# A change to a kernel

A Trainium2 kernel in raw Bass. Each change is traced through the code before it is run; then its result is given, and at the end why.

## The inputs

From the reference program:

~~~python
D_MODEL = 1024
BATCH = 1
SEQ = 256
DEPTH = 2
CHUNK = 64
Q_BLOCK = 128
PLE_DIM = 256
MLA_HEADS = 16
MLA_Q_LORA = D_MODEL // 2
MLA_KV_LORA = D_MODEL // 4
MLA_NOPE = 128
MLA_ROPE = 64
MLA_V = 128
ROPE_THETA = 10000.0
GLA_HEADS = 4
GLA_QK = D_MODEL // 2
GLA_VD = D_MODEL
GLA_DK = GLA_QK // GLA_HEADS
GLA_DV = GLA_VD // GLA_HEADS
GLA_GATE_RANK = 16
GLA_TAU = 16.0
D_FF = 2816
CONV_W = 3
N_MLA = (DEPTH + 1) // 2
N_GLA = DEPTH // 2
DN_ALPHA = (2 * DEPTH) ** 0.25
DN_BETA = (8 * DEPTH) ** -0.25
EPS = 1e-5
NEG_INF = -1e30
N_META = 16
N_A = DEPTH // 2
N_B = DEPTH - N_A
N_HEADS = 8
HEAD_DIM = D_MODEL // N_HEADS
CONV_WIDTH = 3
BLOCK = 128
PAD = (-N_META) % BLOCK
LN_EPS = 1e-5
DEEPNORM_ALPHA = (2 * DEPTH) ** 0.25
DEEPNORM_BETA = (8 * DEPTH) ** -0.25
NEG_INF_2 = -1e30
_drawn_inputs = setup_inputs
def setup_inputs(seed=0):
    out = dict(first_inputs(seed))
    for name, value in second_inputs(seed + 1).items():
        if name != "x":
            out[name + "_2"] = value
    return out
def setup_inputs(seed=0):
    import zlib
    import numpy as np
    out = dict(_drawn_inputs(seed))
    spreads = {}
    factors = {'mla_q_norm': 8.0,
     'mla_kv_norm': 8.0,
     'mla_w_uk': 2.784,
     'gla_b_a': 5.992,
     'gla_o_norm': 33.534,
     'ln1_g': 3.667,
     'ln1_b': 3.928,
     'ln2_g': 3.893,
     'ln2_b': 3.982,
     'ffn_conv_b': 8.0,
     'ple_b_gate': 54.844,
     'f_bias_2': 60.552}
    for name, (base, spread) in spreads.items():
        noise = np.random.default_rng([zlib.crc32(name.encode()), seed]).standard_normal(out[name].shape)
        drawn = base * np.exp(spread * noise) if base else spread * noise
        out[name] = __import__('jax').numpy.asarray(drawn.astype(out[name].dtype))
    for name, factor in factors.items():
        out[name] = (out[name] * factor).astype(out[name].dtype)
    return out
~~~

## The kernel

This version passes the check below. Parts that the changes do not touch are left out, as marked.

~~~python
from contextlib import ExitStack
import numpy as np
import concourse.bass as bass
from concourse import mybir
F32 = mybir.dt.float32
F32R = mybir.dt.float32r
I32 = mybir.dt.int32
ALU = mybir.AluOpType
ACT = mybir.ActivationFunctionType
AX_X = mybir.AxisListType.X
P = 128
D = 1024
KD = D // P
SEQ = 256
META = 16
T = META + SEQ
TOK = slice(META, T)
FF = 2816
NF = FF // P
UNIT = 8 * P
RING = 4
# ... lines 22 to 24 left out
NEG = -1e30
# ... lines 26 to 28 left out
GLA_TAU = 16.0
TWO_PI = 2 * np.pi
MAGIC = 1.5 * 2 ** 23
PHASES = [("mla_in", 7)]
# ... lines 33 to 40 left out
BASE = {}
UNITS = 0
for _name, _n in PHASES:
    BASE[_name] = UNITS
    UNITS += _n
LN = {"mla": 0, "ffn0": 1, "gla": 2, "ffn1": 3, "ffn2": 4, "conv": 5, "ffn3": 6, "ffn4": 7, "att": 8, "ffn5": 9}
X_SPLIT = {}
for _i, _s in enumerate(["init", "ln0", "ln1", "ple0", "ln2", "ln3", "ple1", "ln4", "ln5", "ln6", "ln7", "ln8"]):
    X_SPLIT[_s] = 8 * _i
H_SPLIT = {}
# ... lines 51 to 53 left out
    H_SPLIT[_s] = _c
    _c += _n
CONV_FFNS = (0, 1)
# ... lines 57 to 64 left out
CCOL = {}
# ... lines 66 to 70 left out
    return slice(0, T) if f in (2, 3) else TOK
def build(nc, stream, xT, metaT, pT, pos, params, consts, causal, wa2, out):
    ctx = ExitStack()
    with ctx:
        def sb(name, shape, dt=F32):
            return ctx.enter_context(nc.sbuf_tensor(name, shape, dt))
        def sem(name):
            return ctx.enter_context(nc.semaphore(name))
# ... lines 79 to 83 left out
        a_hi = sb("a_hi", [P, KD, T], F32R)
        a_lo = sb("a_lo", [P, KD, T], F32R)
        b_hi = sb("b_hi", [P, KD, T], F32R)
        b_lo = sb("b_lo", [P, KD, T], F32R)
        h_hi = sb("h_hi", [P, NF, T], F32R)
        h_lo = sb("h_lo", [P, NF, T], F32R)
        work = sb("work", [P, 8192])
        tmp = sb("tmp", [P, 3072])
        mu = sb("mu", [P, T])
        var = sb("var", [P, T])
        acc1 = sb("acc1", [P, T])
        acc2 = sb("acc2", [P, T])
# ... lines 96 to 102 stand in the diff
        def view(buf, at, *dims):
            n = int(np.prod(dims))
            v = buf[:, at:at + n]
            if len(dims) == 2:
                v = v.rearrange("p (a b) -> p a b", a=dims[0])
            return v
        ident = con[:, CCOL["ident"]:CCOL["ident"] + P]
# ... lines 110 to 116 left out
        sq = view(work, 6016, KD, T)
        qn = view(work, 0, 8, SEQ)
        kn = view(work, 2048, 8, SEQ)
        vm = view(work, 4096, 2, 1024)
        qr = view(work, 6144, 4, SEQ)
        c_sq = view(work, 0, 6, SEQ)
        p_raw = view(work, 0, 2, SEQ)
        pp = view(work, 512, 8, SEQ)
# ... lines 125 to 134 left out
        v_sh = view(work, 2176, 3, 1024)
# ... lines 136 to 155 left out
        mask_m = view(tmp, 1024, 384)
# ... lines 157 to 163 stand in the diff
        f_h = view(tmp, 1632, 2, T)
# ... lines 165 to 167 left out
        g_h = view(tmp, 1296, 2, SEQ)
# ... lines 169 to 177 stand in the diff
        unit_done = sem("unit_done")
        in_x, in_meta, in_pos, in_par, in_con, in_p, in_causal, in_wa2, out_done = (
            sem(n) for n in ("in_x", "in_meta", "in_pos", "in_par", "in_con", "in_p", "in_causal", "in_wa2", "out_done"))
        zeroed = sem("zeroed")
        x_hi_ready = sem("x_hi_ready")
        x_split = sem("x_split")
        meta_split = sem("meta_split")
        h_hi_ready = sem("h_hi_ready")
        h_split = sem("h_split")
# ... lines 187 to 189 left out
        y_ready = sem("y_ready")
        sq_ready = sem("sq_ready")
# ... lines 192 to 197 stand in the diff
        x_ready = sem("x_ready")
# ... lines 199 to 216 left out
        scores = sem("scores")
        maxed = sem("maxed")
        exped = sem("exped")
        probs = sem("probs")
        turned = sem("turned")
        turned_sb = sem("turned_sb")
        mixed = sem("mixed")
        gate_tap = sem("gate_tap")
        gate_conv = sem("gate_conv")
        gated = sem("gated")
        up_tap = sem("up_tap")
        h_ready = sem("h_ready")
        p_hi = sem("p_hi")
        p_split = sem("p_split")
        pp_copied = sem("pp_copied")
# ... lines 232 to 274 left out
        def each_unit(eng, phase, body, n=None, first=0):
            n = n or dict(PHASES)[phase]
            base = BASE[phase] + first
            turns = n // RING - (base + n + RING > UNITS)
            if turns < 2:
                turns = 0
            else:
                with eng.Fori(0, turns) as it:
                    for r in range(RING):
                        body(base + RING * it + r, (base + r) % RING, RING * it + r, 2 * it + r // 2, r)
            for i in range(RING * turns, n):
                body(base + i, (base + i) % RING, i, i // 2, i % RING)
# ... lines 287 to 307 left out
        def _(act):
            def hi(u, slot):
                if isinstance(u, int) and u >= UNITS:
                    return
                act.wait_ge(w_landed[slot], (u - slot) * 4 + 16)
                if not (isinstance(u, int) and u < RING):
                    act.wait_ge(unit_done, u - RING + 1)
                nc.scalar.activation(w_hi[:, slot, :], raw[:, slot, :], ACT.Copy).then_inc(w_hi_ready, 1)
# ... lines 316 to 320 left out
            def squares(k, tiles, cols):
# ... lines 322 to 332 stand in the diff
                    if n < KD:
                        act.wait_ge(normed, KD * k + n + 1)
                        nc.scalar.activation(x[:, n, cols], y[:, n, cols], ACT.Identity, scale=pcol("ln_g", KD * k + n),
                                             bias=pcol("ln_b", KD * k + n)).then_inc(x_ready, 1)
                    if n > 0 and k < 9:
# ... lines 338 to 344 stand in the diff
                        act.wait_ge(maxed, a + 1)
                        for b, part in ((0, slice(0, w0)), (1, slice(w0, w0 + w1))):
# ... lines 347 to 400 stand in the diff
                    act.wait_ge(unit_done, u + n + 1)
                    nc.scalar.activation(f_act[:, n % 2, 0:SEQ], ps[:, slot, 0:SEQ], ACT.Sigmoid,
                                         bias=pcol("ple_b", KD * l + n)).then_inc(sig_ready, 1)
                    hi(u + n + RING, slot)
                    act.wait_ge(px_ready, KD * l + n + 1)
                    nc.scalar.activation(b_hi[:, n, TOK], x[:, n, TOK], ACT.Copy).then_inc(x_hi_ready, 1)
            def load_p(l):
# ... lines 408 to 416 stand in the diff
                    hi(u + RING, u % RING)
# ... lines 418 to 433 left out
            nc.scalar.activation(b_hi[:, :, 0:META], x[:, :, 0:META], ACT.Copy).then_inc(meta_split, 1)
# ... lines 435 to 440 stand in the diff
                if n < 6:
                    nc.scalar.activation(c_raw[:, n, :], ps[:, (u + n) % RING, 0:SEQ], ACT.Copy).then_inc(c_copied, 1)
                    nc.scalar.activation(c_sq[:, n, :], ps[:, (u + n) % RING, 0:SEQ], ACT.Square).then_inc(c_copied, 1)
# ... lines 444 to 474 left out
            plain("mla_o", LN["mla"], TOK, 2)
# ... lines 476 to 483 stand in the diff
            act.wait_ge(unit_done, u + 1)
# ... lines 485 to 542 left out
            for t in range(8):
                act.wait_ge(go_h, t + 1)
                nc.scalar.activation(h_hi[:, t, TOK], g_h[:, t % 2, :], ACT.Copy).then_inc(h_hi_ready, 1)
            plain("gla_o", LN["gla"], TOK)
# ... lines 547 to 554 stand in the diff
            for i in range(24):
                u, n = BASE["conv_in"] + i, i // 3
                act.wait_ge(unit_done, u + 1)
# ... lines 558 to 617 left out
        def _(dve):
            def lo(u, slot):
                if isinstance(u, int) and u >= UNITS:
                    return
                dve.wait_ge(w_hi_ready, u + 1)
# ... lines 623 to 629 stand in the diff
                ins[-1].then_inc(dve_step, 1)
                dve.wait_ge(dve_step, steps[0])
            def residual(k, n, bank, cw):
                nc.vector.scalar_tensor_tensor(y[:, n, cw], x[:, n, cw], ALPHA, ps[:, bank, 0:cw.stop - cw.start],
# ... lines 634 to 645 stand in the diff
                    if 0 < n <= KD:
                        dve.wait_ge(dve_step, steps[0] + n)
                        nc.vector.tensor_tensor(y[:, n - 1, cw], y[:, n - 1, cw], var[:, cw], ALU.mult).then_inc(normed, 1)
                    if n >= 3 and k < 9:
                        m = n - 3
                        dve.wait_ge(x_hi_ready, X_SPLIT[split] + m + 1)
                        nc.vector.tensor_tensor(a_lo[:, m, cw], x[:, m, cw], a_hi[:, m, cw].bitcast(F32),
# ... lines 653 to 659 stand in the diff
                        dve.wait_ge(scores, a + 1)
# ... lines 661 to 674 left out
                    if 0 < t <= n_heads:
                        a = first + t - 1
                        at = 4 * (a % 2)
                        dve.wait_ge(exped, 2 * a + 2)
                        link(nc.vector.reciprocal(cols[:, 8 + at:10 + at], cols[:, at + 2:at + 4]))
# ... lines 680 to 689 stand in the diff
                n_cols = cw.stop - cw.start
                conv = f in CONV_FFNS
                base = H_SPLIT[f"ffn{f}"]
                def taps(t, jb, slot, i, dve_count):
# ... lines 694 to 698 left out
                    return nc.vector.scalar_tensor_tensor(t[:, jb, 2:SEQ], ps[:, slot, 0:SEQ - 2],
                                                          par[:, bass.ds(w + i, 1)], t[:, jb, 2:SEQ], ALU.mult, ALU.add)
# ... lines 701 to 710 stand in the diff
                        taps(f_tu, jb, slot, i, f * 2 * NF + i + 1).then_inc(up_conv, 1)
                        dve.wait_ge(gated, f * NF + j + 1)
                        dve.wait_ge(up_conv, f * NF + j + 1)
                        nc.vector.tensor_tensor(f_h[:, jb, 0:n_cols], f_tu[:, jb, 0:n_cols], f_act[:, jb, 0:n_cols],
                                                ALU.mult).then_inc(h_ready, 1)
                    else:
                        dve.wait_ge(unit_done, u + 1)
# ... lines 718 to 740 stand in the diff
                    dve.wait_ge(sig_ready, KD * l + n + 1)
                    link(nc.vector.tensor_tensor(f_act[:, n % 2, 0:SEQ], f_act[:, n % 2, 0:SEQ], pp[:, n, :], ALU.mult))
                    nc.vector.tensor_tensor(x[:, n, TOK], x[:, n, TOK], f_act[:, n % 2, 0:SEQ], ALU.add).then_inc(px_ready, 1)
                    lo_next(u + n)
                    dve.wait_ge(x_hi_ready, X_SPLIT[f"ple{l}"] + n + 1)
                    nc.vector.tensor_tensor(b_lo[:, n, TOK], x[:, n, TOK], b_hi[:, n, TOK].bitcast(F32),
                                            ALU.subtract).then_inc(x_split, 1)
# ... lines 748 to 751 left out
                                      ps[:, 4 + n % 2, P:3 * P].rearrange("p (a b) -> p a b", a=2)).then_inc(vs_copied, 1)
# ... lines 753 to 759 stand in the diff
                for i in range(n_units):
                    u = BASE[phase] + i
                    if i % per == per - 1:
                        dve.wait_ge(unit_done, u + 1)
# ... lines 764 to 776 stand in the diff
            link(nc.vector.tensor_copy(posf, posi))
# ... lines 778 to 815 left out
            dve.wait_ge(c_copied, 13)
# ... lines 817 to 823 stand in the diff
                for i in range(4):
# ... lines 825 to 837 left out
                attention(8 * half, 8, H_SPLIT["mla"] + 8 * half, 8 * half, 128, 256, sm_m, mask_m, True)
# ... lines 839 to 845 stand in the diff
                lo_next(BASE["gla_a"] + i)
# ... lines 847 to 886 left out
            for t in range(8 + 4):
# ... lines 888 to 900 left out
                if 0 <= t - 3 < 8:
                    n = t - 3
                    dve.wait_ge(h_hi_ready, H_SPLIT["gla"] + n + 1)
                    nc.vector.tensor_tensor(h_lo[:, n, TOK], g_h[:, n % 2, :], h_hi[:, n, TOK].bitcast(F32),
                                            ALU.subtract).then_inc(h_split, 1)
# ... lines 906 to 912 stand in the diff
            layer_norm(LN["ffn2"], slice(0, T), "ln4")
# ... lines 914 to 964 left out
        def _(pe):
            def three(dst, wh, wl, xh, xl, first, last):
                nc.tensor.matmul(dst, wh, xh, start=first, stop=False, skip_group_check=True)
                nc.tensor.matmul(dst, wh, xl, start=False, stop=False, skip_group_check=True)
                return nc.tensor.matmul(dst, wl, xh, start=False, stop=last, skip_group_check=True)
            def tile(slot, t):
                return w_hi[:, slot, t * P:(t + 1) * P], w_lo[:, slot, t * P:(t + 1) * P]
            def whole(cw, src_hi, src_lo):
                def body(u, slot, i, j, r):
                    pe.wait_ge(w_lo_ready, u + 1)
                    for k in range(KD):
                        ins = three(ps[:, slot, 0:cw.stop - cw.start], *tile(slot, k), src_hi[:, k, cw], src_lo[:, k, cw],
# ... lines 977 to 986 stand in the diff
                        pe.wait_ge(ready, KD * k + n + 1)
# ... lines 988 to 1076 stand in the diff
                pe.wait_ge(c_copied, 2 * n + 2)
                ins = nc.tensor.matmul(ps[:, 6, at:at + SEQ], ones[:, :], c_sq[:, n, :], start=n in (0, 4), stop=n in (3, 5),
                                       skip_group_check=True)
            ins.then_inc(c_sums, 1)
            pe.wait_ge(c_copied, 13)
            pe.wait_ge(in_con, 16)
# ... lines 1083 to 1088 stand in the diff
                    for q in range(2):
# ... lines 1090 to 1130 left out
                def mla_scores(t, bank):
                    for b, at, width in ((0, 0, P), (1, P, SEQ)):
                        block_q = slice(b * P, (b + 1) * P)
                        dst = ps[:, bank, at:at + width]
                        nc.tensor.matmul(dst, qn[:, t, block_q], kn[:, t, 0:width], start=True, stop=False,
                                         skip_group_check=True)
                        ins = nc.tensor.matmul(dst, qr[:, t // 2, block_q], krm[:, t % 2, 0:width], start=False, stop=True,
                                               skip_group_check=True)
# ... lines 1139 to 1145 stand in the diff
                second = r % 2
                pe.wait_ge(w_lo_ready, u + 1)
                for k in range(8):
                    ins = three(ps[:, (slot - second) % RING, 0:SEQ], *tile(slot, k), h_hi[:, 8 * second + k, TOK],
                                h_lo[:, 8 * second + k, TOK], second == 0 and k == 0, second == 1 and k == 7)
# ... lines 1151 to 1158 stand in the diff
                u = BASE[phase] + i
# ... lines 1160 to 1220 left out
            for bank, src in ((4, g_o), (6, g_osq)):
                for hd in range(4):
                    for v in range(2):
                        ins = nc.tensor.matmul(ps[:, bank + hd // 2, (hd % 2) * 256:(hd % 2 + 1) * 256], ones[:, :],
# ... lines 1225 to 1240 stand in the diff
                    pe.wait_ge(vs_copied, 2 * (n - 1))
# ... lines 1242 to 1250 left out
            u = BASE["kv_f"]
# ... lines 1252 to 1260 stand in the diff
                                       start=True, stop=True, skip_group_check=True)
# ... lines 1262 to 1271 left out
                return ins
# ... lines 1273 to 1282 stand in the diff
def _units(tiles):
# ... lines 1284 to 1295 left out
    for half in (slice(0, 8), slice(8, 16)):
# ... lines 1297 to 1310 left out
        up = i["ffn_w_up"][l]
# ... lines 1312 to 1368 left out
    first = np.where(np.arange(META + P)[None, :] <= META + q, 0.0, NEG)
# ... lines 1370 to 1397 left out
~~~

## The check

Each version is built for the chip and then run in the instruction-level simulator with its race detector on. The run must end, and the outputs must be finite and agree with the reference within bounds. A version can fail by a data race, a semaphore race, a deadlock, NaN or inf, wrong values, a read of memory that it has not written, or a refusal by the build. The simulator fills memory that was never written with NaN and refuses most reads of bytes that still belong to an earlier tile. The race detector takes semaphore waits and drains, with what follows from them, as order. Queue order serves between TensorE's matmuls and transposes, except in the row-tile case below; on another engine it does not order a compute instruction's write after an earlier compute instruction's read, whatever the distance. It also counts as data races, when nothing orders them, two engines on one PSUM bank and 32-partition quadrant, reads included; two matmuls from different row tiles of one tiling mode into one bank and quadrant; and two Pool instructions in which different Q7 cores both read or both write the same 16 partitions, the cores being counted from each operand's start partition. A wait on an engine's compute instruction covers its earlier compute instructions. Most reads of SBUF or PSUM bytes last written under another tensor's name are refused, padding included.

## Change 1, to the kernel above

~~~diff
--- before.py
+++ after.py
@@ -96,7 +96,9 @@
         par = sb("par", [P, NPAR])
         con = sb("con", [P, NCON])
         ones = sb("ones", [P, P])
-        cols = sb("cols", [P, 64])
+        cols = sb("cols", [P, 60])
+        ones1 = sb("ones1", [1, 1])
+        idle = sb("idle", [1, 1])
         icol = sb("icol", [P, 4], I32)
         ps = ctx.enter_context(nc.psum_tensor("ps", [P, 8, 512], F32))
         yf = y[:, :, :].rearrange("p k t -> p (k t)")
@@ -157,7 +159,7 @@
         posf = view(tmp, 1408, SEQ)
         posi = view(tmp, 1664, SEQ).bitcast(I32)
         sm_m = view(tmp, 1408, 2, 384)
-        pt_m = view(tmp, 2176, 384)
+        pt_m = view(tmp, 2176, 2, 384)
         f_tg = view(tmp, 0, 2, T)
         f_tu = view(tmp, 544, 2, T)
         f_act = view(tmp, 1088, 2, T)
@@ -169,9 +171,9 @@
         vT = view(tmp, 0, 2, T)
         mask_a = view(tmp, 544, 416)
         sm_a = view(tmp, 960, 2, 416)
-        pt_a = view(tmp, 1792, 384)
-        ptm_a = view(tmp, 2176, SEQ)
-        cq_col = view(tmp, 2432, 2, 8)
+        pt_a = view(tmp, 1792, 2, 384)
+        ptm_a = view(tmp, 2560, 2, SEQ)
+        cq_col = view(cols, 44, 2, 8)
         w_landed = [sem(f"w_landed{i}") for i in range(RING)]
         w_hi_ready = sem("w_hi_ready")
         w_lo_ready = sem("w_lo_ready")
@@ -192,6 +194,8 @@
         sums_ready = sem("sums_ready")
         stats_ready = sem("stats_ready")
         mean_ready = sem("mean_ready")
+        meansq_ready = sem("meansq_ready")
+        down_tile = sem("down_tile")
         var_ready = sem("var_ready")
         std_ready = sem("std_ready")
         normed = sem("normed")
@@ -322,11 +326,16 @@
                 for n in tiles:
                     act.wait_ge(y_ready, KD * k + n + 1)
                     nc.scalar.activation(sq[:, n, cols], y[:, n, cols], ACT.Square).then_inc(sq_ready, 1)
+            def warm(func):
+                nc.scalar.activation(idle[0:1, 0:1], ones1[0:1, 0:1], func)
+            def hold():
+                nc.scalar.activation(idle[0:1, 0:1], ones1[0:1, 0:1], ACT.Copy)
             def layer_norm(k, cols):
                 n_cols = cols.stop - cols.start
+                warm(ACT.Sqrt)
                 act.wait_ge(stats_ready, k + 1)
+                nc.scalar.activation(var[:, cols], ps[:, 6, 0:n_cols], ACT.Square, scale=1.0 / D).then_inc(meansq_ready, 1)
                 nc.scalar.activation(mu[:, cols], ps[:, 6, 0:n_cols], ACT.Copy, scale=1.0 / D).then_inc(mean_ready, 1)
-                nc.scalar.activation(var[:, cols], ps[:, 6, 0:n_cols], ACT.Square, scale=1.0 / D).then_inc(mean_ready, 1)
                 act.wait_ge(var_ready, k + 1)
                 nc.scalar.activation(var[:, cols], var[:, cols], ACT.Sqrt).then_inc(std_ready, 1)
                 for n in range(KD + 1):
@@ -338,7 +347,7 @@
                         act.wait_ge(x_ready, KD * k + n)
                         nc.scalar.activation(a_hi[:, n - 1, cols], x[:, n - 1, cols], ACT.Copy).then_inc(x_hi_ready, 1)
             def attention(first, n_heads, h_base, w0, w1, sm, pt, ptm):
-                for t in range(n_heads + 1):
+                for t in range(n_heads + 2):
                     if t < n_heads:
                         a = first + t
                         at = 4 * (a % 2)
@@ -347,54 +356,65 @@
                             nc.scalar.activation(sm[:, a % 2, part], sm[:, a % 2, part], ACT.Exp,
                                                  bias=cols[:, at + b:at + b + 1],
                                                  accum_out=cols[:, at + 2 + b:at + 3 + b]).then_inc(exped, 1)
-                    if t > 0:
+                    if 0 < t <= n_heads:
                         a = first + t - 1
                         act.wait_ge(turned, a + 1)
-                        nc.scalar.activation(pt[:, :], ps[:, 6, 0:384], ACT.Copy).then_inc(turned_sb, 1)
+                        if a - first >= 2:
+                            act.wait_ge(mixed, a - 1)
+                        nc.scalar.activation(pt[:, a % 2, :], ps[:, 6 + a % 2, 0:384], ACT.Copy).then_inc(turned_sb, 1)
                         if ptm is not None:
-                            nc.scalar.activation(ptm[0:META, :], ps[0:META, 7, 256:512], ACT.Copy).then_inc(turned_sb, 1)
+                            nc.scalar.activation(ptm[0:META, a % 2, :], ps[0:META, 2 + a % 2, 0:SEQ],
+                                                 ACT.Copy).then_inc(turned_sb, 1)
+                    if t >= 2:
+                        a = first + t - 2
                         act.wait_ge(mixed, a + 1)
-                        nc.scalar.activation(h_hi[:, h_base + t - 1, TOK], ps[:, 7, 0:SEQ], ACT.Copy).then_inc(h_hi_ready, 1)
+                        nc.scalar.activation(h_hi[:, h_base + t - 2, TOK], ps[:, a % 2, 0:SEQ], ACT.Copy).then_inc(h_hi_ready, 1)
             def ffn(f):
                 cw = ffn_cols(f)
                 n_cols = cw.stop - cw.start
                 conv = f in CONV_FFNS
                 def up(u, slot, i, j, r):
                     jb = r // 2
-                    hi(u + RING, slot)
                     if conv:
+                        act.wait_ge(unit_done, u + 1)
+                        hold()
                         tap, done = ((f_tg, gate_tap), (f_tu, up_tap))[r % 2]
                         nc.scalar.activation(tap[:, jb, 0:n_cols], ps[:, slot, 0:n_cols], ACT.Identity,
                                              scale=par[:, bass.ds(COL["conv_w"] + (3 * f + 2) * 2 * NF + i, 1)],
                                              bias=par[:, bass.ds(COL["conv_b"] + f * 2 * NF + i, 1)]).then_inc(done, 1)
+                        hi(u + RING, slot)
                         if r % 2 == 0:
                             act.wait_ge(gate_conv, f * NF + j + 1)
                             nc.scalar.activation(f_act[:, jb, 0:n_cols], f_tg[:, jb, 0:n_cols],
                                                  ACT.Gelu_apprx_tanh).then_inc(gated, 1)
-                    elif r % 2 == 0:
-                        nc.scalar.activation(f_act[:, jb, 0:n_cols], ps[:, slot, 0:n_cols], ACT.Silu).then_inc(gated, 1)
+                    else:
+                        hi(u + RING, slot)
+                        if r % 2 == 0:
+                            nc.scalar.activation(f_act[:, jb, 0:n_cols], ps[:, slot, 0:n_cols], ACT.Silu).then_inc(gated, 1)
                     if r % 2 == 1:
                         act.wait_ge(h_ready, f * NF + j + 1)
-                        nc.scalar.activation(cols[0:1, 60:61], par[0:1, 0:1], ACT.Copy)
+                        hold()
                         nc.scalar.activation(h_hi[:, bass.ds(j, 1), cw], f_h[:, jb:jb + 1, 0:n_cols],
                                              ACT.Copy).then_inc(h_hi_ready, 1)
                 def down(u, slot, i, j, r):
                     hi(u + RING, slot)
+                warm(ACT.Gelu_apprx_tanh if conv else ACT.Silu)
                 each_unit(act, f"up{f}", up)
-                each_unit(act, f"down{f}", down, 11)
-                squares(LN[f"ffn{f}"], range(4), cw)
-                each_unit(act, f"down{f}", down, 11, 11)
-                squares(LN[f"ffn{f}"], range(4, 8), cw)
+                if conv:
+                    split_p(f)
+                for half in range(2):
+                    last = BASE[f"down{f}"] + 11 * half + 10
+                    each_unit(act, f"down{f}", down, 10, 11 * half)
+                    squares(LN[f"ffn{f}"], range(4 * half, 4 * half + 4), cw)
+                    hi(last + RING, last % RING)
+            def projected(l, i):
+                u = BASE[f"proj{l}"] + i
+                act.wait_ge(unit_done, u + 1)
+                for b in range(2):
+                    two = pp[:, 4 * i + 2 * b:4 * i + 2 * b + 2, :].rearrange("p a b -> p (a b)")
+                    nc.scalar.activation(two, ps[:, 4 + b, :], ACT.Copy).then_inc(pp_copied, 1)
+                hi(u + RING, u % RING)
             def embedding(l):
-                u = BASE[f"proj{l}"]
-                for i in range(2):
-                    slot = (u + i) % RING
-                    act.wait_ge(unit_done, u + i + 1)
-                    nc.scalar.activation(pp[:, 4 * i:4 * i + 2, :].rearrange("p a b -> p (a b)"), ps[:, slot, :],
-                                         ACT.Copy).then_inc(pp_copied, 1)
-                    nc.scalar.activation(pp[:, 4 * i + 2:4 * i + 4, :].rearrange("p a b -> p (a b)"), ps[:, 4 + i, :],
-                                         ACT.Copy).then_inc(pp_copied, 1)
-                    hi(u + i + RING, slot)
                 u = BASE[f"gate{l}"]
                 for n in range(KD):
                     slot = (u + n) % RING
@@ -408,9 +428,8 @@
                 act.dma_start(p_raw, pT[l].rearrange("(k p) t -> p k t", p=P)).then_inc(in_p, 16)
             def split_p(l):
                 act.wait_ge(in_p, 16 * (l + 1))
-                act.wait_ge(unit_done, BASE[f"proj{l}"])
                 for n in range(2):
-                    nc.scalar.activation(h_hi[:, n, TOK], p_raw[:, n, :], ACT.Copy).then_inc(p_hi, 1)
+                    nc.scalar.activation(b_hi[:, n, TOK], p_raw[:, n, :], ACT.Copy).then_inc(p_hi, 1)
             def plain(phase, k, cw, per=1):
                 for i in range(dict(PHASES)[phase]):
                     u = BASE[phase] + i
@@ -435,6 +454,7 @@
             act.wait_ge(rope_arg, 1)
             nc.scalar.activation(sinT, sinT, ACT.Sin).then_inc(rope_tab, 1)
             nc.scalar.activation(cosT, cosT, ACT.Sin).then_inc(rope_tab, 1)
+            act.wait_ge(zeroed, 2)
             u = BASE["mla_in"]
             for n in range(7):
                 act.wait_ge(unit_done, u + n + 1)
@@ -476,8 +496,9 @@
             layer_norm(LN["mla"], TOK)
             load_p(0)
             ffn(0)
-            split_p(0)
+            projected(0, 0)
             layer_norm(LN["ffn0"], TOK)
+            projected(0, 1)
             embedding(0)
             act.dma_start(g_wa2[0:32, :], wa2).then_inc(in_wa2, 16)
             u = BASE["gla_a"]
@@ -547,8 +568,9 @@
             layer_norm(LN["gla"], TOK)
             load_p(1)
             ffn(1)
-            split_p(1)
+            projected(1, 0)
             layer_norm(LN["ffn1"], TOK)
+            projected(1, 1)
             embedding(1)
             ffn(2)
             layer_norm(LN["ffn2"], slice(0, T))
@@ -623,7 +645,7 @@
                 nc.vector.tensor_tensor(w_lo[:, slot, :], raw[:, slot, :], w_hi[:, slot, :].bitcast(F32),
                                         ALU.subtract).then_inc(w_lo_ready, 1)
             def lo_next(u):
-                lo(u + RING - 1, (u + RING - 1) % RING)
+                lo(u + RING, u % RING)
             steps = [0]
             def link(*ins):
                 steps[0] += 1
@@ -634,12 +656,13 @@
                                                ALU.mult, ALU.add).then_inc(y_ready, 1)
             def layer_norm(k, cw, split):
                 n_cols = cw.stop - cw.start
-                dve.wait_ge(mean_ready, 2 * k + 2)
+                dve.wait_ge(meansq_ready, k + 1)
                 link(nc.vector.scalar_tensor_tensor(var[:, cw], ps[:, 7, 0:n_cols], 1.0 / D, var[:, cw],
                                                     ALU.mult, ALU.subtract))
                 nc.vector.tensor_scalar(var[:, cw], var[:, cw], 0.0, EPS, ALU.max, ALU.add).then_inc(var_ready, 1)
                 dve.wait_ge(std_ready, k + 1)
                 link(nc.vector.reciprocal(var[:, cw], var[:, cw]))
+                dve.wait_ge(mean_ready, k + 1)
                 for n in range(KD + 3):
                     if n < KD:
                         nc.vector.tensor_tensor(y[:, n, cw], y[:, n, cw], mu[:, cw], ALU.subtract).then_inc(dve_step, 1)
@@ -653,7 +676,7 @@
                                                 ALU.subtract).then_inc(x_split, 1)
                 steps[0] += KD
             def attention(first, n_heads, h_base, h_tile, w0, w1, sm, mask, mla):
-                for t in range(n_heads + 2):
+                for t in range(n_heads + 3):
                     if t < n_heads:
                         a = first + t
                         at, bank = 4 * (a % 2), 4 + a % 2
@@ -680,10 +703,10 @@
                         nc.vector.tensor_scalar(sm[:, a % 2, 0:w0], sm[:, a % 2, 0:w0], cols[:, 8 + at:9 + at], None, ALU.mult)
                         nc.vector.tensor_scalar(sm[:, a % 2, w0:w0 + w1], sm[:, a % 2, w0:w0 + w1],
                                                 cols[:, 9 + at:10 + at], None, ALU.mult).then_inc(probs, 1)
-                    if t >= 2:
-                        n = h_tile + t - 2
-                        dve.wait_ge(h_hi_ready, h_base + t - 1)
-                        nc.vector.tensor_tensor(h_lo[:, n, TOK], ps[:, 7, 0:SEQ], h_hi[:, n, TOK].bitcast(F32),
+                    if t >= 3:
+                        n = h_tile + t - 3
+                        dve.wait_ge(h_hi_ready, h_base + t - 2)
+                        nc.vector.tensor_tensor(h_lo[:, n, TOK], ps[:, (first + t - 3) % 2, 0:SEQ], h_hi[:, n, TOK].bitcast(F32),
                                                 ALU.subtract).then_inc(h_split, 1)
             def ffn(f):
                 cw = ffn_cols(f)
@@ -701,10 +724,10 @@
                 def up(u, slot, i, j, r):
                     jb = r // 2
                     if r % 2 == 0:
-                        lo(u + RING - 1, (slot + RING - 1) % RING)
                         if conv:
                             dve.wait_ge(gate_tap, f * NF + j + 1)
                             taps(f_tg, jb, slot, i, f * 2 * NF + i + 1).then_inc(gate_conv, 1)
+                        lo(u + RING, slot)
                         return
                     if conv:
                         dve.wait_ge(up_tap, f * NF + j + 1)
@@ -718,23 +741,27 @@
                         dve.wait_ge(gated, f * NF + j + 1)
                         nc.vector.scalar_tensor_tensor(f_h[:, jb, 0:n_cols], ps[:, slot, 0:n_cols], 0.5,
                                                        f_act[:, jb, 0:n_cols], ALU.mult, ALU.mult).then_inc(h_ready, 1)
-                    lo(u + RING - 1, (slot + RING - 1) % RING)
+                    lo(u + RING, slot)
                     dve.wait_ge(h_hi_ready, base + j + 1)
                     nc.vector.tensor_tensor(h_lo[:, bass.ds(j, 1), cw], f_h[:, jb:jb + 1, 0:n_cols],
                                             h_hi[:, bass.ds(j, 1), cw].bitcast(F32), ALU.subtract).then_inc(h_split, 1)
                 def down(u, slot, i, j, r):
-                    lo(u + RING - 1, (slot + RING - 1) % RING)
+                    lo(u + RING, slot)
                 each_unit(dve, f"up{f}", up)
-                each_unit(dve, f"down{f}", down, 11)
+                if conv:
+                    split_p(f)
                 for half in range(2):
-                    dve.wait_ge(unit_done, BASE[f"down{f}"] + 11 * (half + 1))
+                    last = BASE[f"down{f}"] + 11 * half + 10
+                    each_unit(dve, f"down{f}", down, 10, 11 * half)
                     for n in range(4):
-                        residual(LN[f"ffn{f}"], 4 * half + n, (4 if half == 0 else 0) + n, cw)
-                    if half == 0:
-                        each_unit(dve, f"down{f}", down, 11, 11)
+                        if n < 3:
+                            dve.wait_ge(down_tile, 6 * f + 3 * half + n + 1)
+                        else:
+                            dve.wait_ge(unit_done, last + 1)
+                        residual(LN[f"ffn{f}"], 4 * half + n, 4 * (1 - half) + n, cw)
+                    lo_next(last)
             def embedding(l):
-                for i in range(2):
-                    lo_next(BASE[f"proj{l}"] + i)
+                lo_next(BASE[f"proj{l}"] + 1)
                 dve.wait_ge(pp_copied, 4 * (l + 1))
                 u = BASE[f"gate{l}"]
                 for n in range(KD):
@@ -753,7 +780,7 @@
             def split_p(l):
                 for n in range(2):
                     dve.wait_ge(p_hi, 2 * l + n + 1)
-                    nc.vector.tensor_tensor(h_lo[:, n, TOK], p_raw[:, n, :], h_hi[:, n, TOK].bitcast(F32),
+                    nc.vector.tensor_tensor(b_lo[:, n, TOK], p_raw[:, n, :], b_hi[:, n, TOK].bitcast(F32),
                                             ALU.subtract).then_inc(p_split, 1)
             def plain(phase, k, cw, per=1):
                 n_units = dict(PHASES)[phase]
@@ -764,13 +791,14 @@
                         residual(k, i // per, (u - per + 1) % RING, cw)
                     lo_next(u)
             nc.vector.memset(ones[:, :], 1.0).then_inc(zeroed, 1)
+            nc.vector.memset(ones1[:, :], 1.0).then_inc(zeroed, 1)
             nc.vector.memset(krm.rearrange("p a b -> p (a b)"), 0.0).then_inc(zeroed, 1)
             dve.wait_ge(in_x, 16 * KD)
             for n in range(KD):
                 dve.wait_ge(x_hi_ready, n + 1)
                 nc.vector.tensor_tensor(a_lo[:, n, TOK], x[:, n, TOK], a_hi[:, n, TOK].bitcast(F32),
                                         ALU.subtract).then_inc(x_split, 1)
-            for u in range(RING - 1):
+            for u in range(RING):
                 lo(u, u)
             dve.wait_ge(in_con, 16)
             dve.wait_ge(in_pos, 48)
@@ -817,7 +845,7 @@
             dve.wait_ge(c_split, 6)
             nc.vector.tensor_tensor(kr_raw, kr_raw, cosT, ALU.mult)
             link(nc.vector.tensor_tensor(qr_t[:, 0, :], ps[:, 7, 0:SEQ], sinT, ALU.mult))
-            dve.wait_ge(zeroed, 2)
+            dve.wait_ge(zeroed, 3)
             nc.vector.tensor_tensor(krm[0:64, 0, :], kr_raw[0:64, :], qr_t[0:64, 0, :], ALU.add).then_inc(kr_ready, 1)
             nc.vector.tensor_tensor(krm[64:P, 1, :], kr_raw[64:P, :], qr_t[64:P, 0, :], ALU.add).then_inc(kr_ready, 1)
             for half in range(2):
@@ -839,7 +867,7 @@
             plain("mla_o", LN["mla"], TOK, 2)
             layer_norm(LN["mla"], TOK, "ln0")
             ffn(0)
-            split_p(0)
+            lo_next(BASE["proj0"])
             layer_norm(LN["ffn0"], TOK, "ln1")
             embedding(0)
             for i in range(5):
@@ -906,7 +934,7 @@
             plain("gla_o", LN["gla"], TOK)
             layer_norm(LN["gla"], TOK, "ln2")
             ffn(1)
-            split_p(1)
+            lo_next(BASE["proj1"])
             layer_norm(LN["ffn1"], TOK, "ln3")
             embedding(1)
             ffn(2)
@@ -977,10 +1005,23 @@
                                     k == 0, k == KD - 1)
                     ins.then_inc(unit_done, 1)
                 return body
+            def opening(phase, cw, src_hi, src_lo, x_count, n_units=3):
+                base = BASE[phase]
+                pe.wait_ge(w_lo_ready, base + n_units)
+                for k in range(KD):
+                    pe.wait_ge(x_split, x_count + k + 1)
+                    for u in range(base, base + n_units):
+                        ins = three(ps[:, u % RING, 0:cw.stop - cw.start], *tile(u % RING, k), src_hi[:, k, cw],
+                                    src_lo[:, k, cw], k == 0, k == KD - 1)
+                        if k == KD - 1:
+                            ins.then_inc(unit_done, 1)
+            def stream_product(phase, cw, src_hi, src_lo, x_stage, n_units=3):
+                opening(phase, cw, src_hi, src_lo, X_SPLIT[x_stage], n_units)
+                each_unit(pe, phase, whole(cw, src_hi, src_lo), dict(PHASES)[phase] - n_units, n_units)
             def stats(k, cw, pooled):
                 n_cols = cw.stop - cw.start
                 pe.wait_ge(sums_ready, 2 * k + 2)
-                for bank, acc, src, ready in ((6, acc1, y, y_ready), (7, acc2, sq, sq_ready)):
+                for bank, acc in ((6, acc1), (7, acc2)):
                     nc.tensor.matmul(ps[:, bank, 0:n_cols], ones[:, :], acc[:, cw], start=True, stop=False, skip_group_check=True)
                 for n in range(pooled, KD):
                     for bank, src, ready in ((6, y, y_ready), (7, sq, sq_ready)):
@@ -988,89 +1029,89 @@
                         ins = nc.tensor.matmul(ps[:, bank, 0:n_cols], ones[:, :], src[:, n, cw], start=False,
                                                stop=n == KD - 1, skip_group_check=True)
                 ins.then_inc(stats_ready, 1)
-            def ffn(f, src_hi, src_lo, x_count):
+            def ffn(f, src_hi, src_lo, x_stage):
                 cw = ffn_cols(f)
                 n_cols = cw.stop - cw.start
                 base = H_SPLIT[f"ffn{f}"]
-                pe.wait_ge(x_split, x_count)
-                each_unit(pe, f"up{f}", whole(cw, src_hi, src_lo))
+                stream_product(f"up{f}", cw, src_hi, src_lo, x_stage)
                 for half in range(2):
+                    bank = 4 * (1 - half)
                     def down(u, slot, i, j, r):
                         pe.wait_ge(w_lo_ready, u + 1)
                         if half == 0:
-                            pe.wait_ge(h_split, base + 2 * i + 2)
+                            pe.wait_ge(h_split, base + 2 * i + 4)
                         for kk in range(2):
-                            k = bass.ds(2 * i + kk, 1)
+                            k = bass.ds(2 * i + 2 + kk, 1)
                             for q in range(4):
-                                dst = ps[:, 4 * (1 - half) + q:4 * (1 - half) + q + 1, 0:n_cols]
-                                ins = three(dst, *tile(slot, 4 * kk + q), h_hi[:, k, cw], h_lo[:, k, cw], False, False)
-                        ins.then_inc(unit_done, 1)
-                    def down_first(u, slot, i):
-                        pe.wait_ge(w_lo_ready, u + 1)
-                        pe.wait_ge(h_split, base + (2 if half == 0 else NF))
-                        for kk in range(2):
-                            for q in range(4):
-                                ins = three(ps[:, 4 * (1 - half) + q, 0:n_cols], *tile(slot, 4 * kk + q),
-                                            h_hi[:, kk, cw], h_lo[:, kk, cw], kk == 0, False)
+                                ins = three(ps[:, bank + q:bank + q + 1, 0:n_cols], *tile(slot, 4 * kk + q),
+                                            h_hi[:, k, cw], h_lo[:, k, cw], False, False)
                         ins.then_inc(unit_done, 1)
                     u = BASE[f"down{f}"] + 11 * half
-                    down_first(u, u % RING, 0)
-                    each_unit(pe, f"down{f}", lambda u, s, i, j, r: down(u, s, i + 1, j, r), 10, 11 * half + 1)
-                stats(LN[f"ffn{f}"], cw, 4)
-            def embedding(l, x_count):
+                    pe.wait_ge(w_lo_ready, u + 1)
+                    pe.wait_ge(h_split, base + (2 if half == 0 else NF))
+                    for kk in range(2):
+                        for q in range(4):
+                            ins = three(ps[:, bank + q, 0:n_cols], *tile(u % RING, 4 * kk + q), h_hi[:, kk, cw],
+                                        h_lo[:, kk, cw], kk == 0, False)
+                    ins.then_inc(unit_done, 1)
+                    each_unit(pe, f"down{f}", down, 9, 11 * half + 1)
+                    u += 10
+                    pe.wait_ge(w_lo_ready, u + 1)
+                    pe.wait_ge(h_split, base + NF)
+                    for q in range(4):
+                        for kk in range(2):
+                            ins = three(ps[:, bank + q, 0:n_cols], *tile(u % RING, 4 * kk + q), h_hi[:, 20 + kk, cw],
+                                        h_lo[:, 20 + kk, cw], False, kk == 1)
+                        ins.then_inc(down_tile if q < 3 else unit_done, 1)
+            def project(l, i):
+                u = BASE[f"proj{l}"] + i
+                slot = u % RING
+                pe.wait_ge(w_lo_ready, u + 1)
                 pe.wait_ge(p_split, 2 * (l + 1))
-                for i in range(2):
-                    u = BASE[f"proj{l}"] + i
-                    slot = u % RING
-                    pe.wait_ge(w_lo_ready, u + 1)
-                    for q in range(4):
-                        bank = slot if q < 2 else 4 + i
-                        dst = ps[:, bank, (q % 2) * SEQ:(q % 2 + 1) * SEQ]
-                        for k in range(2):
-                            ins = three(dst, *tile(slot, 2 * q + k), h_hi[:, k, TOK], h_lo[:, k, TOK], k == 0, k == 1)
-                    ins.then_inc(unit_done, 1)
-                pe.wait_ge(x_split, x_count)
-                each_unit(pe, f"gate{l}", whole(TOK, a_hi, a_lo))
+                if i:
+                    pe.wait_ge(pp_copied, 4 * l + 2)
+                for q in range(4):
+                    dst = ps[:, 4 + q // 2, (q % 2) * SEQ:(q % 2 + 1) * SEQ]
+                    for k in range(2):
+                        ins = three(dst, *tile(slot, 2 * q + k), b_hi[:, k, TOK], b_lo[:, k, TOK], k == 0, k == 1)
+                ins.then_inc(unit_done, 1)
             def wide(phase, cw, k, h_count):
                 pe.wait_ge(h_split, h_count)
                 each_unit(pe, phase, whole(cw, h_hi, h_lo))
                 stats(k, cw, 6)
-            def attention(first, n_heads, h_base, scores_of, pt, ptm, p_of, value, w0, per):
-                for t in range(-1, n_heads):
-                    if t >= 0:
-                        a = first + t
-                        pe.wait_ge(probs, a + 1)
-                        if t > 0:
-                            pe.wait_ge(turned_sb, per(t - 1))
-                            pe.wait_ge(h_split, h_base + t)
-                        p0, p1 = p_of(a)
-                        k0 = META if ptm is not None else 0
-                        for s, src in enumerate((p0[:, k0:k0 + P], p1[:, k0:k0 + P], p1[:, k0 + P:k0 + 2 * P])):
-                            ins = nc.tensor.transpose(ps[:, 6, s * P:(s + 1) * P], src, ident)
-                        if ptm is not None:
-                            for b, p in enumerate((p0, p1)):
-                                ins = nc.tensor.matmul(ps[0:META, 7, 256 + b * P:256 + (b + 1) * P], p[:, 0:META], ident,
-                                                       start=True, stop=True, skip_group_check=True)
-                        ins.then_inc(turned, 1)
-                    for nxt in ((0, 1) if t < 0 else (t + 2,)):
-                        if nxt < n_heads:
-                            a = first + nxt
-                            if nxt >= 2:
-                                pe.wait_ge(maxed, a - 1)
-                            scores_of(nxt, 4 + a % 2).then_inc(scores, 1)
-                    if t >= 0:
-                        a = first + t
-                        pe.wait_ge(turned_sb, per(t))
-                        v0, v1, v_meta = value(t)
-                        nc.tensor.matmul(ps[:, 7, 0:SEQ], v0, pt[:, 0:SEQ], start=True, stop=False, skip_group_check=True)
-                        ins = nc.tensor.matmul(ps[:, 7, P:SEQ], v1, pt[:, SEQ:384], start=False, stop=ptm is None,
+            def attention(first, n_heads, h_base, scores_of, pt, ptm, p_of, value, per):
+                for nxt in (0, 1):
+                    scores_of(nxt, 4 + (first + nxt) % 2).then_inc(scores, 1)
+                for t in range(n_heads):
+                    a = first + t
+                    pe.wait_ge(probs, a + 1)
+                    if t >= 2:
+                        pe.wait_ge(turned_sb, per(t - 2))
+                    p0, p1 = p_of(a)
+                    k0 = META if ptm is not None else 0
+                    for s, src in enumerate((p0[:, k0:k0 + P], p1[:, k0:k0 + P], p1[:, k0 + P:k0 + 2 * P])):
+                        ins = nc.tensor.transpose(ps[:, 6 + a % 2, s * P:(s + 1) * P], src, ident)
+                    if ptm is not None:
+                        for b, p in enumerate((p0, p1)):
+                            ins = nc.tensor.matmul(ps[0:META, 2 + a % 2, b * P:(b + 1) * P], p[:, 0:META], ident,
+                                                   start=True, stop=True, skip_group_check=True)
+                    ins.then_inc(turned, 1)
+                    if t + 2 < n_heads:
+                        pe.wait_ge(maxed, a + 1)
+                        scores_of(t + 2, 4 + a % 2).then_inc(scores, 1)
+                    pe.wait_ge(turned_sb, per(t))
+                    if t >= 2:
+                        pe.wait_ge(h_split, h_base + t - 1)
+                    v0, v1, v_meta = value(t)
+                    nc.tensor.matmul(ps[:, a % 2, 0:SEQ], v0, pt[:, a % 2, 0:SEQ], start=True, stop=False,
+                                     skip_group_check=True)
+                    ins = nc.tensor.matmul(ps[:, a % 2, P:SEQ], v1, pt[:, a % 2, SEQ:384], start=False, stop=ptm is None,
+                                           skip_group_check=True)
+                    if ptm is not None:
+                        ins = nc.tensor.matmul(ps[:, a % 2, 0:SEQ], v_meta, ptm[0:META, a % 2, :], start=False, stop=True,
                                                skip_group_check=True)
-                        if ptm is not None:
-                            ins = nc.tensor.matmul(ps[:, 7, 0:SEQ], v_meta, ptm[0:META, :], start=False, stop=True,
-                                                   skip_group_check=True)
-                        ins.then_inc(mixed, 1)
-            pe.wait_ge(x_split, 8)
-            each_unit(pe, "mla_in", whole(TOK, a_hi, a_lo))
+                    ins.then_inc(mixed, 1)
+            stream_product("mla_in", TOK, a_hi, a_lo, "init")
             pe.wait_ge(zeroed, 1)
             for n in range(6):
                 at = 0 if n < 4 else SEQ
@@ -1083,6 +1124,8 @@
             nc.tensor.matmul(ps[:, 7, 0:SEQ], swap, kr_raw, start=True, stop=True).then_inc(kr_swapped, 1)
             for half in range(2):
                 pe.wait_ge(c_split, 6)
+                if half:
+                    pe.wait_ge(h_split, H_SPLIT["mla"] + 8)
                 for i in range(4):
                     u = BASE[f"mla_qn{half}"] + i
                     pe.wait_ge(w_lo_ready, u + 1)
@@ -1139,7 +1182,7 @@
                     return ins
                 attention(8 * half, 8, H_SPLIT["mla"] + 8 * half, mla_scores, pt_m, None,
                           lambda a: (sm_m[:, a % 2, 0:P], sm_m[:, a % 2, P:384]),
-                          lambda t: (vm[:, 0, t * P:(t + 1) * P], vm[:, 1, t * P:(t + 1) * P], None), 128,
+                          lambda t: (vm[:, 0, t * P:(t + 1) * P], vm[:, 1, t * P:(t + 1) * P], None),
                           lambda t, half=half: 8 * half + t + 1)
             pe.wait_ge(h_split, H_SPLIT["ffn0"])
             def mla_o(u, slot, i, j, r):
@@ -1151,8 +1194,11 @@
                 ins.then_inc(unit_done, 1)
             each_unit(pe, "mla_o", mla_o)
             stats(LN["mla"], TOK, 6)
-            ffn(0, a_hi, a_lo, X_SPLIT["ln1"])
-            embedding(0, X_SPLIT["ple0"])
+            ffn(0, a_hi, a_lo, "ln0")
+            project(0, 0)
+            stats(LN["ffn0"], TOK, 4)
+            project(0, 1)
+            stream_product("gate0", TOK, a_hi, a_lo, "ln1")
             pe.wait_ge(x_split, X_SPLIT["ln2"])
             whole(TOK, b_hi, b_lo)(BASE["gla_a"], BASE["gla_a"] % RING, 0, 0, 0)
             def by_token(phase, i, first_bank):
@@ -1225,16 +1271,19 @@
                                                src[:, 2 * hd + v, :], start=v == 0, stop=v == 1, skip_group_check=True)
             ins.then_inc(go_sums, 1)
             wide("gla_o", TOK, LN["gla"], H_SPLIT["ffn1"])
-            ffn(1, a_hi, a_lo, X_SPLIT["ln3"])
-            embedding(1, X_SPLIT["ple1"])
+            ffn(1, a_hi, a_lo, "ln2")
+            project(1, 0)
+            stats(LN["ffn1"], TOK, 4)
+            project(1, 1)
+            stream_product("gate1", TOK, a_hi, a_lo, "ln3")
             pe.wait_ge(meta_lo, 1)
-            ffn(2, b_hi, b_lo, X_SPLIT["ln4"])
-            pe.wait_ge(x_split, X_SPLIT["ln5"])
-            each_unit(pe, "conv_in", whole(slice(0, T), a_hi, a_lo))
+            ffn(2, b_hi, b_lo, "ple1")
+            stats(LN["ffn2"], slice(0, T), 4)
+            stream_product("conv_in", slice(0, T), a_hi, a_lo, "ln4")
             wide("conv_out", slice(0, T), LN["conv"], H_SPLIT["ffn3"])
-            ffn(3, a_hi, a_lo, X_SPLIT["ln6"])
-            pe.wait_ge(x_split, X_SPLIT["ln7"])
-            each_unit(pe, "kv_k", whole(slice(0, T), a_hi, a_lo))
+            ffn(3, a_hi, a_lo, "ln5")
+            stats(LN["ffn3"], slice(0, T), 4)
+            stream_product("kv_k", slice(0, T), a_hi, a_lo, "ln6")
             def turn_values(n):
                 pe.wait_ge(vT_copied, n + 1)
                 if n >= 2:
@@ -1252,9 +1301,9 @@
             whole(slice(0, T), a_hi, a_lo)(u, u % RING, 0, 0, 0)
             turn_values(7)
             pe.wait_ge(vs_copied, 16)
-            ffn(4, a_hi, a_lo, X_SPLIT["ln7"])
-            pe.wait_ge(x_split, X_SPLIT["ln8"])
-            each_unit(pe, "att_q", whole(TOK, a_hi, a_lo))
+            ffn(4, a_hi, a_lo, "ln6")
+            stats(LN["ffn4"], TOK, 4)
+            stream_product("att_q", TOK, a_hi, a_lo, "ln7")
             pe.wait_ge(c_ready, 1)
             for b in range(2):
                 ins = nc.tensor.matmul(ps[:, 4, 8 * b:8 * b + 8], cum_c[0:8, META + b * P:META + (b + 1) * P], ident[0:8, 0:8],
@@ -1273,10 +1322,11 @@
             attention(16, 8, H_SPLIT["att"], att_scores, pt_a, ptm_a,
                       lambda a: (sm_a[:, a % 2, 0:144], sm_a[:, a % 2, 144:416]),
                       lambda t: (v_sh[:, 1, t * P:(t + 1) * P], v_sh[:, 2, t * P:(t + 1) * P],
-                                 v_sh[0:META, 0, t * P:(t + 1) * P]), 144,
+                                 v_sh[0:META, 0, t * P:(t + 1) * P]),
                       lambda t: 16 + 2 * (t + 1))
             wide("att_o", TOK, LN["att"], H_SPLIT["ffn5"])
-            ffn(5, a_hi, a_lo, 96)
+            ffn(5, a_hi, a_lo, "ln8")
+            stats(LN["ffn5"], TOK, 4)
 def _tiles(w):
     k, n = w.shape
     return w.reshape(k // P, P, n // P, P).transpose(2, 0, 1, 3)
~~~

### Trace

1. Hunks in order.
- `cols` shrinks to 60; `ones1` and `idle` are new; `pt_m`, `pt_a` and `ptm_a` become double; `cq_col` moves to `cols` 44..59.
- Semaphores `meansq_ready` and `down_tile` are new.
- ACT: `warm` and `hold` are added; `layer_norm` squares before it copies `mu`; attention runs one stage deeper with banks 6/7, 2/3 and 0/1 alternating.
- ACT `ffn`: conv waits `unit_done`, taps, then calls `hi`; the other branch calls `hi`, then Silu. The last unit of each down half is split off; `split_p` moves into `b_hi`; `projected` uses banks 4 and 5.
- DVE: `lo_next` goes from `u + RING - 1` to `u + RING`; `up` and `down` follow; four initial `lo` calls; residuals wait on `down_tile`; `zeroed` counts to 3.
- PE: `opening`, `stream_product`, a down phase with its last unit by output tile, `project`, the new attention, and `stats` moved out of `ffn`.

2. Views. `pt_m` is 2176..2944 of 3072. `pt_a` is 1792..2560 and `ptm_a` 2560..3072, an exact fit. `sm_a` ends at 960+832 = 1792. `cq_col` takes 16 columns from 44 and ends at 60, the new width. Attention's own scalars in `cols` reach 8+4+2 = 14. Other uses of `cols` are left out.

3. Does `ones1` have a writer before its first read? DVE memsets it as the second `zeroed` increment, and ACT has `act.wait_ge(zeroed, 2)` before the `mla_in` copies, while every printed `warm` and `hold` call comes later. PE's wait for 1 still covers `ones`, and the wait for `krm` rose to 3. These counts agree.

4. Layer norm. `var` Square increments `meansq_ready` to k+1; DVE then reads bank 7 and `var` while ACT copies bank 6 to `mu`. The banks differ, and `dve.wait_ge(mean_ready, k + 1)` stands before the first use of `mu`. With one increment per layer the count k+1 is right.

5. Down phase of one half. The first unit uses k = 0,1. The nine middle units have i = 0..8 and k = 2i+2, 2i+3, that is 2..19. The last uses 20,21 with `stop` at kk = 1. The waits `base + 2 * i + 4` run from 4 to 20 and match. `down_tile` gets 3 per half, and DVE waits 6f+3·half+n+1 for n = 0..2 and `unit_done` for n = 3. While PE fills bank q+1, DVE reads bank q: distinct banks.

6. Does `project(l, 0)` overwrite banks 4 and 5 before half 0's residuals are read? It waits `w_lo_ready` for the proj unit, and that `lo` belongs to a down unit of half 1, behind the half-0 residuals on DVE. A wait on an engine's compute instruction covers its earlier compute instructions, so the reads come first. Item 1 waits `pp_copied` 4l+2, which covers ACT's two copies.

7. Deadlock around proj and stats: ACT ends `ffn` with `hi(last + RING)`, then `projected(0,0)`, which needs unit proj0. PE's project needs `p_split`, produced by DVE right after `up`. DVE's `lo_next(BASE["proj0"])` needs ACT's `hi` in `projected(0,0)`, which precedes the stats wait. The opening of `gate0` needs `lo` of base+2 = proj0+4, and DVE issues exactly that before its layer norm. No cycle appears.

8. Ring protocol. PE writes bank u%4 for unit u+4 after only `pe.wait_ge(w_lo_ready, u + 1)` taken at that later unit, so value u+5. That value comes from `lo(u+4)`, which itself waits `w_hi_ready` u+5 from `hi(u+4)`. Hence every reader of bank u%4 must precede `lo(u+4)` on DVE, precede `hi(u+4)` on ACT, or be awaited on the way.
- Conv: ACT taps the bank and then calls `hi(u + RING, slot)`. DVE runs `taps` and then `lo(u + RING, slot)`. Both readers lie ahead.
- Gate of the embedding: Sigmoid stands before `hi(u + n + RING, slot)`. Closed.

9. Is the same true for the other FFNs, f = 2..5? ACT in the `else` branch:
`hi(u + RING, slot)`
`if r % 2 == 0: nc.scalar.activation(f_act[...], ps[:, slot, 0:n_cols], ACT.Silu).then_inc(gated, 1)`.
The bank is read after `hi`. So `w_hi_ready` u+5 says nothing about Silu.

DVE at r = 0 with `conv` false skips the tap block and goes straight to `lo(u + RING, slot)` and `return`. It does not wait `gated` there. That wait comes at r = 1.

10. First trip, base b, slot s = b%4.
- PE: units b, b+1, b+2 in `opening`, then b+3, all with weights that can be ready early.
- ACT: `hi(b+4)` passes once `unit_done` reaches b+1 and increments `w_hi_ready` to b+5; then Silu reads bank s.
- DVE: `lo(b+4)` passes on `w_hi_ready` b+5 and raises `w_lo_ready` to b+5, alongside Silu.
- PE: unit b+4 waits `w_lo_ready` b+5 and writes bank s with `start`.
Silu(b) and the matmuls of b+4 touch one bank on all quadrants, with no wait between them.

11. Could another chain order them? `whole` has no other wait. DVE's work ahead of `lo(b+4)` is older: on a middle trip it holds `gated` and `h_hi_ready` of pair j-1, and ACT issued those before Silu of pair j. `w_landed` depends on the weight load only. The wait `gated` f·NF+j+1 sits on DVE after `lo(u+4)`, at the up unit, and gates `lo(u+5)`, one too late. In the version before, `lo(u+4)` was issued at r = 1 after the `gated` wait and the bank read; moving it by one unit dropped that order. For i = 0, 2, ..., 40 of 44 the next occupant of the bank is still in the up phase, so the pair recurs; for i = 42 the down phase waits `h_split`.

12. Up units at r = 1 are clean: DVE reads the bank in `scalar_tensor_tensor` before `lo(u + RING, slot)`.

13. Attention: PE waits `turned_sb` per(t-2) before reusing bank 6+a%2 and `h_split` h_base+t-1 before reusing bank a%2; ACT waits `mixed` a-1 before reusing `pt`. These close.

14. Weighing. Counts, views and the deadlock paths printed hold. The one fault is the unordered ACT read and TensorE write of a ring bank in FFNs 2 to 5. The Trainium skill's PSUM page has it that a TensorE write and a ScalarE access to one bank and quadrant must be kept apart by semaphores, since the hardware does not arbitrate. On timing Silu may usually finish first, but a detector that goes by waits finds the pair on every schedule. The forecast is a data race, reached first in `ffn(2)`.

Verdict before the run: it fails with a data race (chance of passing: 5 in 100).

### Result

The version failed with a data race.

~~~text
PsumBankConflict: PSUM bank conflict (core 0): PE WRITE(ps) and the earlier DVE READ(ps) both use PSUM bank 3, partitions 0-31, and nothing orders them: the earlier instruction is DVE instruction #218 and engine PE is only synchronized with DVE instructions through #217.
Prior Instruction I-3364 : DVE TensorScalarPtr wait:S[unit_done]>=29 out=[dt.float32@y_set+16:[[2176, 128], [1, 256]]] in=[dt.float32@x_set+16:[[2176, 128], [1, 256]], 1.4142135623730951, dt.float32@ps_set+1536:[[4096, 128], [1, 256]]] op0=AluOpType.mult reverse0=False op1=AluOpType.add reverse1=False apply_transpose=False is_tensor_scalar_addr=False is_scalar_tensor_tensor=True is_tensor_tensor_scan=False negate_second_output=False  update:S[y_ready]++1
Current Instruction I-6524 :  PE Matmult wait:S[w_lo_ready]>=R[PE_tmp_6521] out=[dt.float32@ps_set+1536:[[4096, 128], [1, 256]]] in=[dt.float32r@h_hi_set+16:[[5984, 128], [1, 256]], dt.float32r@w_hi_set+3072:[[4096, 128], [1, 128]]] start_tensor_calc=True stop_tensor_calc=False tile_size=(128, 128) tile_position=(0, 0) 
~~~

## Trying a fix

The message pairs a DVE residual with a later PE matmul in bank 3. The DVE read waits `unit_done` 29 and uses tile 0 of `x`: it is the residual of the first `mla_o` pair, units 27 and 28. `mla_o` puts both in bank (27 % 4) = 3. Unit 31 opens that bank again, from `h_hi` tile 0 and weight slot 3, after `w_lo_ready` 32. With the changed `lo_next`, `plain` issues `lo(31)` at unit 27, before the residual at unit 28; hence DVE #217 against #218. A pair needs both its `lo` calls after its residual, which `plain` can supply without undoing `lo_next` elsewhere. Step 8's ring rule was not applied to `plain` with `per` 2. The slip steps 9 to 11 found, Silu after `hi` in FFNs 2 to 5, is real too; it needs Silu before `hi`, behind its own `unit_done` wait.

~~~diff
--- before.py
+++ after.py
@@ -389,7 +389,8 @@
                                                  ACT.Gelu_apprx_tanh).then_inc(gated, 1)
                     else:
+                        if r % 2 == 0:
+                            act.wait_ge(unit_done, u + 1)
+                            nc.scalar.activation(f_act[:, jb, 0:n_cols], ps[:, slot, 0:n_cols], ACT.Silu).then_inc(gated, 1)
                         hi(u + RING, slot)
-                        if r % 2 == 0:
-                            nc.scalar.activation(f_act[:, jb, 0:n_cols], ps[:, slot, 0:n_cols], ACT.Silu).then_inc(gated, 1)
                     if r % 2 == 1:
                         act.wait_ge(h_ready, f * NF + j + 1)
@@ -790,5 +791,6 @@
                         dve.wait_ge(unit_done, u + 1)
                         residual(k, i // per, (u - per + 1) % RING, cw)
-                    lo_next(u)
+                        for back in range(per):
+                            lo_next(u - per + 1 + back)
             nc.vector.memset(ones[:, :], 1.0).then_inc(zeroed, 1)
             nc.vector.memset(ones1[:, :], 1.0).then_inc(zeroed, 1)
~~~

Unit 31 now waits for a `lo` issued after the residual of units 27 and 28, and each later pair repeats this. Units 28 to 30 already have their weights, so the delay closes no cycle, and the counts stay. Silu now stands before the `hi` that the next `lo` waits for. The risk is a further bank reader behind a `lo_next` in left-out lines, likely in `conv_in`, the GLA phases or `kv_k`. Chance of passing: 66 in 100.

The patched version failed with a data race.

~~~text
RaceCondition: Single-core race (core 0)
WRITE(idle) without proper synchronization with prior op WRITE(idle) which is Activation instruction #214, but this WRITE is only synchronized with Activation instructions through #212.
Prior Instruction I-551 : ACT Activation out=[dt.float32@idle_set:[[1, 1], [1, 1]]] in=[dt.float32@ones1_set:[[1, 1], [1, 1]], 0, 1, 0] func=ActivationFunctionType.Gelu_apprx_tanh 
Current Instruction I-562 : ACT Activation wait:S[unit_done]>=R[Activation_tmp_559] out=[dt.float32@idle_set:[[1, 1], [1, 1]]] in=[dt.float32@ones1_set:[[1, 1], [1, 1]], 0, 1, 0] func=ActivationFunctionType.Copy 
  Fi
~~~

### A second try, on top of the first

The first patch held for its bank: that conflict is gone and the run goes on into `ffn(0)`, where a fault that it hid shows. Activation #214 is `warm(ACT.Gelu_apprx_tanh)`, which writes `idle`; the next writer is the first `hold()` of `up`, with function Copy. Its `unit_done` wait covers Activation only through #212, and queue order does not order two writes on this engine. The text is cut after "Fi". The change brought this in by giving all `warm` and `hold` calls one element. The same slip recurs: the `hold` before `h_hi` is followed by the next gate unit's `hold` with nothing waiting on it between. Each kind needs its own cell. Then `gate_conv` or `h_ready` covers the previous tap `hold`, `h_ready` the previous `h_hi` one, and a layer's waits the previous `warm`.

~~~diff
--- before.py
+++ after.py
@@ -99,5 +99,5 @@
         cols = sb("cols", [P, 60])
         ones1 = sb("ones1", [1, 1])
-        idle = sb("idle", [1, 1])
+        idle = sb("idle", [1, 3])
         icol = sb("icol", [P, 4], I32)
         ps = ctx.enter_context(nc.psum_tensor("ps", [P, 8, 512], F32))
@@ -328,7 +328,7 @@
                     nc.scalar.activation(sq[:, n, cols], y[:, n, cols], ACT.Square).then_inc(sq_ready, 1)
             def warm(func):
-                nc.scalar.activation(idle[0:1, 0:1], ones1[0:1, 0:1], func)
-            def hold():
-                nc.scalar.activation(idle[0:1, 0:1], ones1[0:1, 0:1], ACT.Copy)
+                nc.scalar.activation(idle[0:1, 2:3], ones1[0:1, 0:1], func)
+            def hold(cell):
+                nc.scalar.activation(idle[0:1, cell:cell + 1], ones1[0:1, 0:1], ACT.Copy)
             def layer_norm(k, cols):
                 n_cols = cols.stop - cols.start
@@ -378,5 +378,5 @@
                     if conv:
                         act.wait_ge(unit_done, u + 1)
-                        hold()
+                        hold(0)
                         tap, done = ((f_tg, gate_tap), (f_tu, up_tap))[r % 2]
                         nc.scalar.activation(tap[:, jb, 0:n_cols], ps[:, slot, 0:n_cols], ACT.Identity,
@@ -395,5 +395,5 @@
                     if r % 2 == 1:
                         act.wait_ge(h_ready, f * NF + j + 1)
-                        hold()
+                        hold(1)
                         nc.scalar.activation(h_hi[:, bass.ds(j, 1), cw], f_h[:, jb:jb + 1, 0:n_cols],
                                              ACT.Copy).then_inc(h_hi_ready, 1)
~~~

Every cell of `idle` now has a DVE answer to a later ACT instruction between two of its writes, so the detector should find order at each. With `cols` at 60, `ones1` at 1 and `idle` at 3 elements, the three come to the former 64. No semaphore count changes. The remaining risk lies after `ffn(0)`: a bank reader behind `lo_next` or `hi` in left-out lines, or another overlap that this race hid. Chance of passing: 66 in 100.

The patched version passed the check.

The run passes with all edits together, so the bank order and the `idle` cells hold in the check; no edit was tried alone, the Silu hunk included, and the patched version was not run on a chip. The first patch orders the bank reads, giving up early issue of a pair's first `lo` and of `hi` before Silu. The `idle` edits only quiet the detector: nothing printed reads `idle`, so they change no output that the printed code shows. "Each kind needs its own cell" is too strong: a wait between the writes that covers the first would also serve. "It needs Silu before `hi`" is too strong as well: a DVE wait for `gated` before `lo(u + RING, slot)` would also order Silu.

## Why change 1 failed

The rule, from the code: where a later unit u + RING writes the bank that unit u filled, `lo(u + RING)` must be ordered after the last read of that bank, unless another wait of PE covers that read; for a pair that bank is the one of its first unit. Before the change `lo_next(27)` issued `lo(30)`, and `lo(31)` followed the residual. A chip is exposed too: the Trainium skill's PSUM page says that a TensorE write meeting a VectorE read in one bank and quadrant is a hardware error. Whether they overlap in time was not run.

The second rule is the detector's: two ACT writes of one element need a wait or an explicit drain that covers the first. Before the change one such write stood in each pair, with `h_ready` between. Nothing printed reads `idle`, so its value decides no output.

The trace in hindsight. The outcome, a data race, was forecast from another pair than the one reported. Step 8 set the right test, but no step applied it to `plain` with per = 2, and no step looked at two writes of `idle`.

Step 14 is false: "The one fault" omits the `mla_o` residual and the `idle` writes, and "reached first in `ffn(2)`" should be `mla_o`. Step 11 is false: "For i = 0, 2, ..., 40" should end at 38, since i = 40 is followed four units later by index 44, the first down unit, which writes banks 4 to 7.

The Silu pair of steps 9 to 11 stands by the code, though no run shows it. The patched version does not have it: Silu now precedes `hi(u + RING, slot)`, so the `w_hi_ready` wait in `lo(u + RING, slot)` covers it.

To carry over. When a change lets a ring refill be released one unit earlier, check every phase that releases refills against its last bank reader, above all phases where one read covers several units (here per = 2). For this detector, two writes of one scratch element on ACT also need a wait or an explicit drain between them that covers the first, even when nothing reads the element.
